# A change to a kernel

A Trainium2 kernel in raw Bass. Each change is traced through the code before it is run; then its result is given, and at the end why.

## The inputs

From the reference program:

~~~python
D_MODEL = 1024
BATCH = 1
SEQ = 1024
DEPTH = 1
CHUNK = 64
Q_BLOCK = 128
FOX_HEAD_DIM = 64
FOX_WIDTH = D_MODEL // 2
FOX_HEADS = FOX_WIDTH // FOX_HEAD_DIM
MLSTM_HEAD_DIM = 128
MLSTM_WIDTH = D_MODEL - FOX_WIDTH
MLSTM_HEADS = MLSTM_WIDTH // MLSTM_HEAD_DIM
MIX_WIDTH = FOX_WIDTH + MLSTM_WIDTH
CONV_WIDTH = 4
D_FF = 2816
N_MOD = 9
EPS = 1e-6
IN_SIZES = (FOX_WIDTH, FOX_WIDTH, FOX_WIDTH, FOX_HEADS,
            MLSTM_WIDTH, MLSTM_WIDTH, MLSTM_WIDTH, MLSTM_WIDTH, MLSTM_HEADS, MLSTM_HEADS)
IN_COLS = sum(IN_SIZES)
kernel_name = 'hymba_fox_mlstm_macaron_adaln'
_drawn_inputs = setup_inputs
def setup_inputs(seed: int = 0) -> dict:
    key = jax.random.key(seed)
    ks = jax.random.split(key, 20)
    f32 = jnp.float32
    def dense(k, shape, fan_in):
        return jax.random.normal(k, shape, f32) * fan_in ** -0.5
    def small(k, shape, s=0.02):
        return jax.random.normal(k, shape, f32) * s
    L = DEPTH
    return {
        'x': jax.random.normal(ks[0], (BATCH, SEQ, D_MODEL), f32),
        'c': jax.random.normal(ks[1], (BATCH, D_MODEL), f32),
        'w_ada': dense(ks[2], (L, D_MODEL, N_MOD * D_MODEL), D_MODEL),
        'b_ada': small(ks[3], (L, N_MOD * D_MODEL)),
        'w_ffn1_in': dense(ks[4], (L, D_MODEL, 2 * D_FF), D_MODEL),
        'w_ffn1_out': dense(ks[5], (L, D_FF, D_MODEL), D_FF),
        'w_mix_in': dense(ks[6], (L, D_MODEL, IN_COLS), D_MODEL),
        'b_fox_f': jnp.linspace(1.0, 5.0, FOX_HEADS, dtype=f32)[None] + small(ks[7], (L, FOX_HEADS), 0.1),
        'b_m_i': small(ks[8], (L, MLSTM_HEADS), 0.1),
        'b_m_f': jnp.linspace(3.0, 6.0, MLSTM_HEADS, dtype=f32)[None] + small(ks[9], (L, MLSTM_HEADS), 0.1),
        'w_conv': dense(ks[10], (L, CONV_WIDTH, 2 * MLSTM_WIDTH), CONV_WIDTH),
        'b_conv': small(ks[11], (L, 2 * MLSTM_WIDTH)),
        'g_mhn': 1.0 + small(ks[12], (L, MLSTM_WIDTH)),
        'w_mix_out': dense(ks[13], (L, MIX_WIDTH, D_MODEL), MIX_WIDTH),
        'w_ffn2_in': dense(ks[14], (L, D_MODEL, 2 * D_FF), D_MODEL),
        'w_ffn2_out': dense(ks[15], (L, D_FF, D_MODEL), D_FF),
        'g_final': 1.0 + small(ks[16], (D_MODEL,)),
    }
def setup_inputs(seed=0):
    import zlib
    import numpy as np
    out = dict(_drawn_inputs(seed))
    spreads = {}
    factors = {'b_m_i': 64.0, 'b_conv': 8.0, 'g_mhn': 24.86, 'g_final': 2.836}
    for name, (base, spread) in spreads.items():
        noise = np.random.default_rng([zlib.crc32(name.encode()), seed]).standard_normal(out[name].shape)
        drawn = base * np.exp(spread * noise) if base else spread * noise
        out[name] = jnp.asarray(drawn.astype(out[name].dtype))
    for name, factor in factors.items():
        out[name] = (out[name] * factor).astype(out[name].dtype)
    return out
~~~

## The kernel

This version passes the check below. Parts that the changes do not touch are left out, as marked.

~~~python
from contextlib import ExitStack
import concourse.bass as bass
from concourse import mybir
F32 = mybir.dt.float32
F32R = mybir.dt.float32r
BF16 = mybir.dt.bfloat16
ALU = mybir.AluOpType
ACT = mybir.ActivationFunctionType
AX = mybir.AxisListType
P = 128
BANK = 512
EPS = 1e-6
NEG = -1e30
class Core:
    X, H_HI, H_LO = 0, 32, 64
    T1_HI, T2_HI, T2_LO, T4_HI = 0, 8, 16, 24
    W_RAW = (96, 140)
    RING_A, RING_B = 112, 156
# ... lines 19 to 25 stand in the diff
    def __init__(self, nc, ctx, x):
        self.nc, self.ctx, self.sems = nc, ctx, []
        self.S, self.D = x.shape[1], x.shape[2]
        self.KD = self.D // P
        self.NS = self.S // P
# ... lines 31 to 38 left out
        self.bank = ctx.enter_context(nc.psum_tensor("bank", [P, 8, BANK], F32))
        self.mod_rows = nc.dram_tensor("mod_rows", (9 * self.D,), F32, kind="Internal").ap()
    def sb(self, name, shape, dt=F32, ctx=None):
        return (ctx or self.ctx).enter_context(self.nc.sbuf_tensor(name, shape, dt))
    def at(self, name, shape, kb, dt=F32):
        return self.nc.alloc_sbuf_tensor_at(name, shape, dt, offset=self.origin + int(kb * 1024))
    def sem(self, name):
        self.sems.append(self.nc.alloc_semaphore(name=name))
        return self.sems[-1]
    def kept_sem(self, name):
        return self.nc.alloc_semaphore(name=name)
# ... lines 50 to 52 left out
        self.sems = []
    def mod(self, m):
        return self.mod_rows[m * self.D:(m + 1) * self.D].partition_broadcast(P)
class Norm:
    DVE_TILES = (5, 7)
    def __init__(self, core, tag, shift, scale1, junk, xn, first_bank, places=None):
# ... lines 59 to 71 left out
        self.hi_done = s(f"{tag}_hi_done")
        self.lo_done = s(f"{tag}_lo_done")
# ... lines 74 to 83 left out
    def inverse(self, pool, t):
        c = self.c
        pool.wait_ge(self.squared, t + 1)
        pool.tensor_scalar(c.rms[:, 1, t:t + 1], c.rms[:, 0, t:t + 1], 1.0 / c.D, EPS,
                           ALU.mult, ALU.add).then_inc(self.mean_done, 1)
        pool.wait_ge(self.mean_done, t + 1)
        pool.tensor_tensor(c.rms[:, 2, t:t + 1], c.rms[:, 1, t:t + 1], c.neg_half[:, t:t + 1],
                           ALU.pow).then_inc(self.rms_done, 1)
# ... lines 92 to 138 left out
    def turn_raw(self, pe, t):
# ... lines 140 to 142 left out
        if t >= 2:
            pe.wait_ge(self.lo_done, t - 1)
            pe.wait_ge(self.hi_done, t - 1)
        for half in range(2):
            for k in range(4):
                mm = pe.transpose(c.bank[:, self.bank_of(t) + half, k * P:(k + 1) * P],
# ... lines 149 to 155 stand in the diff
        four = [P, 4, BANK]
# ... lines 157 to 163 left out
        self.hi_done = {op: s(f"{tag}_{op}_hi_done") for op in self.OPS}
        self.lo_done = {op: s(f"{tag}_{op}_lo_done") for op in self.OPS}
        self.made = {op: s(f"{tag}_{op}_made") for op in ("t1", "t2", "t3", "t4")}
# ... lines 167 to 170 left out
    def source(self, op, k):
# ... lines 172 to 176 left out
    def hi(self, op, k):
# ... lines 178 to 181 left out
    def lo(self, op, k):
# ... lines 183 to 186 left out
    def cut_hi(self, act, op, ready=None):
        for k in range(4):
            if op in self.made:
                act.wait_ge(self.made[op], k + 1)
            if ready is not None:
                act.wait_ge(ready, k + 1)
            act.copy(self.hi(op, k), self.source(op, k)).then_inc(self.hi_done[op], 1)
    def cut_lo(self, eng, op, after=None):
        for k in range(4):
            eng.wait_ge(self.hi_done[op], k + 1)
            if after is not None:
                eng.wait_ge(self.made[after], k + 1)
            eng.tensor_tensor(self.lo(op, k), self.source(op, k), self.hi(op, k).bitcast(F32),
                              ALU.subtract).then_inc(self.lo_done[op], 1)
# ... lines 201 to 205 left out
            dve.tensor_tensor(self.source("t1", k), self.source("b12", k), self.source("b11", k),
                              ALU.subtract).then_inc(self.made["t1"], 1)
# ... lines 208 to 212 left out
            dve.tensor_tensor(self.source("t2", k), self.source("b22", k), self.source("t1", k),
                              ALU.subtract).then_inc(self.made["t2"], 1)
# ... lines 215 to 219 left out
            pool.tensor_tensor(self.source("t3", k), self.source("b22", k), self.source("b12", k),
                               ALU.subtract).then_inc(self.made["t3"], 1)
# ... lines 222 to 225 left out
            dve.tensor_tensor(self.source("t4", k), self.source("b21", k), self.source("t2", k),
                              ALU.subtract).then_inc(self.made["t4"], 1)
class InWeights:
    N, R = 14, 7
    def __init__(self, core, tag, buf, w_in):
        self.c, self.buf = core, buf
# ... lines 232 to 234 left out
        self.summed = core.kept_sem(f"{tag}_in_summed")
        self.hi_done, self.lo_done = core.kept_sem(f"{tag}_in_hi_done"), core.kept_sem(f"{tag}_in_lo_done")
# ... lines 237 to 241 left out
    def block(self, b, g, f, k):
        return self.buf.raw_in[b % 2][:, g, f, 4 * k:4 * k + 4, :].rearrange("p k n -> p (k n)")
# ... lines 244 to 267 stand in the diff
            pool.wait_ge(self.summed, 8 * b + 3 + g)
            pool.tensor_tensor(self.block(b, g, 0, 0), self.buf.s1[:, g, :], self.block(b, g, 0, 0),
                               ALU.subtract).then_inc(self.summed, 1)
    def sum4(self, pool, b):
        for g in range(2):
            pool.wait_ge(self.lo_done, self.N * b + 3 + g)
            pool.wait_ge(self.summed, 8 * b + 5 + g)
            pool.tensor_tensor(self.block(b, g, 0, 1), self.block(b, g, 0, 1), self.block(b, g, 0, 0),
                               ALU.subtract).then_inc(self.summed, 1)
    def cut_hi(self, act, b, m, freed=None):
# ... lines 278 to 285 stand in the diff
    def cut_lo(self, pool, b, m):
        q = self.N * b + m
        pool.wait_ge(self.hi_done, q + 1)
        pool.tensor_tensor(self.lo(q), self.source(b, m), self.hi(q).bitcast(F32), ALU.subtract)\
            .then_inc(self.lo_done, 1)
class FfnBuffers:
    def __init__(self, core, w_ada):
# ... lines 293 to 299 left out
        self.s1 = c.at("ffn_s1", [P, 2, BANK], c.S_TEMP)
# ... lines 301 to 307 left out
        at = [c.SMALL]
# ... lines 309 to 314 left out
        self.bcol = small("b_ada_cols", [P, M * KD])
# ... lines 316 to 322 stand in the diff
        self.w_stage = c.at("ffn_w_stage", [P, 12, BANK], c.W_STAGE)
        op = lambda n, j, i: c.at(f"ffn_{n}{j}", [P, 2, BANK], c.OPS[j] + 4 * i, F32R)
        self.a_hi, self.a_lo = [op("a_hi", j, 0) for j in range(2)], [op("a_lo", j, 1) for j in range(2)]
        self.w_hi, self.w_lo = [op("w_hi", j, 2) for j in range(2)], [op("w_lo", j, 3) for j in range(2)]
# ... lines 327 to 333 left out
    def t_row(self, j):
        return self.t_low[:, j, :] if j < 3 else self.t_high[:, j - 3, :]
class Start:
    RING = 4
    STEPS = 8
    COLS = 896
    TILES = COLS // P
    def __init__(self, core, x, c_vec, w_ada, b_ada, buf, halved):
        self.c, self.x, self.c_vec, self.w_ada, self.b_ada, self.hv = core, x, c_vec, w_ada, b_ada, halved
        D = core.D
        self.M = w_ada.shape[2] // D
        self.acc = buf.lead_acc[:, :]
        self.ring = [buf.ada_ring[:, r, :] for r in range(self.RING)]
# ... lines 347 to 360 left out
        self.summed, self.cols_ready, self.cols_kept = s("ada_summed"), s("mod_cols_ready"), s("mod_cols_kept")
# ... lines 362 to 367 left out
    def load(self, sp, first_weights):
        KD, D = self.c.KD, self.c.D
# ... lines 370 to 529 left out
        at = slice((b - 1) * self.TILES + 2 * self.c.KD, b * self.TILES + 2 * self.c.KD)
# ... lines 531 to 549 left out
class FfnOut:
# ... lines 551 to 622 stand in the diff
    def wait_used(self, eng, n):
        p, j = divmod(n, self.J)
        if j == self.J - 1:
# ... lines 626 to 702 stand in the diff
            cols = slice(i * P, (i + 1) * P)
            a_hi, a_lo = self.op(self.buf.a_hi, n)[:, cols], self.op(self.buf.a_lo, n)[:, cols]
            w_hi, w_lo = self.op(self.buf.w_hi, n), self.op(self.buf.w_lo, n)
            dst, first = self.c.bank[:, bank, :], j == 0 and p in self.FRESH
            pe.matmul(dst, a_hi, w_hi, start=first, stop=False, skip_group_check=True)
            pe.matmul(dst, a_hi, w_lo, start=False, stop=False, skip_group_check=True)
            mm = pe.matmul(dst, a_lo, w_hi, start=False, stop=True, skip_group_check=True)
            if j == self.J - 1:
                mm.then_inc(self.y_ready, 1)
        if j < self.J - 1:
            mm.then_inc(self.used, 1)
    def evict(self, dve, p, i):
        at, d = self.ORDER.index(p), self.TARGET[p][1]
# ... lines 716 to 723 left out
    def add(self, dve, p, i):
        at, (h, d) = self.ORDER.index(p), self.TARGET[p]
        e, t = 4 * at + i, 4 * h + i
        part = self.c.xres[:, t, d * BANK:(d + 1) * BANK]
        dve.wait_ge(self.evicted, e + 1)
        dve.wait_ge(self.x_loaded[h], 64)
        dve.tensor_tensor(part, self.buf.tmp[:, e % 2, :], part, ALU.add).then_inc(self.added, 1)
    def final(self, t):
        return 4 * self.ORDER.index("p2" if t < 4 else "p4") + t % 4 + 1
def ffn(core, tag, buf, halved, weights, w_out, spill, x_dram, gate_row, next_mod=None, g_final=None, out=None,
# ... lines 734 to 739 stand in the diff
    p_ready = s("p_ready")
# ... lines 741 to 749 stand in the diff
    norm = Norm(core, tag + "n", buf.shift[:, :], buf.scale1[:, :], buf.junk[:, :], buf.xn, 0,
# ... lines 751 to 765 stand in the diff
            weights.load(sp, 1)
            for b in range(STEPS):
                rest = start and 1 <= b <= start.STEPS
# ... lines 769 to 775 stand in the diff
                if b + 2 < STEPS:
                    sp.wait_ge(weights.lo_done, N * (b + 1))
# ... lines 778 to 783 left out
                if b == LAST:
                    sp.wait_ge(weights.lo_done, N * STEPS)
                    for n in range(fo.EARLY):
# ... lines 787 to 797 stand in the diff
                    fo.load_a(sp, n)
                if n >= 3:
                    fo.load_w(sp, n)
                if n == 4:
                    sp.dma_start(buf.gate[:, :], core.mod(gate_row)).then_inc(fo.gate_loaded, 16)
                if n in fo.X_AT:
                    t = fo.X_AT.index(n)
                    sp.dma_start(core.xres[:, t, :], x_dram[t * P:(t + 1) * P, :])\
                        .then_inc(fo.x_loaded[t // 4], 16)
                if n == 44:
                    if next_mod is not None:
                        norm.load(sp, next_mod)
# ... lines 810 to 815 stand in the diff
                    sp.wait_ge(norm.scaled, t + 1)
# ... lines 817 to 819 left out
        def _(pool):
# ... lines 821 to 837 left out
            for b in range(1, STEPS):
                weights.sum13(pool, b)
                for m in range(N):
                    if m == 2:
                        weights.sum2(pool, b)
# ... lines 843 to 856 stand in the diff
        @block.scalar
        def _(act):
# ... lines 859 to 873 stand in the diff
                act.activation(part(0, i), part(0, i), ACT.Silu).then_inc(silu_done, 1)
# ... lines 875 to 892 left out
            for b in range(STEPS):
                for m in range(N):
# ... lines 895 to 897 left out
                        silu11(b)
# ... lines 899 to 910 stand in the diff
                fo.cut_hi(act, n)
                if 71 <= n < 75:
                    act.wait_ge(fo.added, fo.final(n - 71))
# ... lines 914 to 922 left out
        @block.vector
        def _(dve):
            def hidden11(b):
# ... lines 926 to 961 stand in the diff
                start.dve_modulate(dve, 0)
                halved.cut_lo(dve, "b11")
                halved.make_t1(dve, start.h_b12)
# ... lines 965 to 974 left out
            for b in range(STEPS):
# ... lines 976 to 997 left out
                if start and b == start.STEPS + 1:
                    start.dve_rows(dve)
                make_c22(b, 0)
# ... lines 1001 to 1026 stand in the diff
                if at >= 1 and j - 1 in fo.EVICT_AT[at == 6]:
                    fo.add(dve, fo.ORDER[at - 1], fo.EVICT_AT[at == 6].index(j - 1))
# ... lines 1029 to 1039 left out
            for t in range(NS + 2):
# ... lines 1041 to 1045 left out
                    if 3 <= t < 7:
                        scale_out(t + 1)
# ... lines 1048 to 1054 stand in the diff
        @block.tensor
        def _(pe):
            def product(b, m):
                q, g, i = N * b + m, m % 2, m // 2
                op, fresh = PRODUCTS[i], i in (0, 2, 4)
# ... lines 1060 to 1066 stand in the diff
                    pe.wait_ge(c21_made, 2 * b - 1 + g)
                if i == 3:
                    pe.wait_ge(u2_made, 2 * b + 1 + g)
# ... lines 1070 to 1078 stand in the diff
                    w_hi, w_lo = [w[:, k * P:(k + 1) * P] for w in (weights.hi(q), weights.lo(q))]
                    h_hi, h_lo = halved.hi(op, k), halved.lo(op, k)
# ... lines 1081 to 1086 left out
            for b in range(STEPS):
                for m in range(N):
                    product(b, m)
                    if start and m == 3 and 2 <= b <= start.STEPS + 1:
# ... lines 1091 to 1098 stand in the diff
class Chain:
    def __init__(self, eng, sem):
        self.eng, self.sem, self.base, self.done, self.per = eng, sem, 0, 0, 0
    def at(self, i):
        if isinstance(i, int) and i == 0:
            self.start, self.per = self.done, 0
        elif self.per == 0:
            self.per = self.done - self.start
        if not (isinstance(i, int) and i == 0):
            self.base, self.done = i * self.per, self.start
    def leave(self, n):
        self.base, self.done = 0, self.start + n * self.per
# ... lines 1111 to 1114 left out
class MixerStart:
    def __init__(self, core, w_mix_in, b_fox_f, b_m_i, b_m_f, w_conv, b_conv, g_mhn):
        KD = core.KD
        FH, MH, TAPS = b_fox_f.shape[1], b_m_i.shape[1], w_conv.shape[1]
        NG = FH + 2 * MH
        self.core, self.biases, self.w_conv, self.b_conv, self.g_mhn = (core, (b_fox_f, b_m_i, b_m_f), w_conv,
                                                                        b_conv, g_mhn)
# ... lines 1122 to 1126 left out
        self.w_hi = sb("w_hi", [P, 2, KD * P], F32R)
        self.w_lo = sb("w_lo", [P, 2, KD * P], F32R)
# ... lines 1129 to 1133 left out
        self.w_loaded = [s("w_loaded0"), s("w_loaded1")]
        self.w_hi_done = [s("w_hi_done0"), s("w_hi_done1")]
        self.w_lo_done = [s("w_lo_done0"), s("w_lo_done1")]
# ... lines 1137 to 1140 left out
    def w_load(self, sp, slot, c, src):
        if not (isinstance(c, int) and c == 0):
            sp.wait_ge(self.w_lo_done[slot], c)
        dst = self.raw_w[:, slot, :].rearrange("p (k n) -> p k n", n=src.shape[2])
# ... lines 1145 to 1152 left out
        dst = self.w_hi[:, slot, :] if dst is None else dst
# ... lines 1154 to 1158 left out
        with self.core.nc.allow_non_contiguous_dma(reason="16 gate columns"):
            sp.dma_start(self.gw_raw[:, :, 0:FH], w_in[:, :, COL_F:COL_F + FH]).then_inc(self.small_loaded, 16)
            sp.dma_start(self.gw_raw[:, :, FH:NG], w_in[:, :, COL_MG:COL_MG + 2 * MH]).then_inc(self.small_loaded, 16)
        for lo, hi, src in zip((0, FH, FH + MH), (FH, FH + MH, NG), self.biases):
# ... lines 1163 to 1165 left out
        for lo, hi, src in ((0, R0, self.w_conv.rearrange("a w (c p) -> (a w c) p", p=P)),
                            (R0, R1, self.b_conv.rearrange("a (c p) -> (a c) p", p=P)),
                            (R1, R1 + MH, self.g_mhn.rearrange("a (c p) -> (a c) p", p=P))):
# ... lines 1169 to 1171 left out
    def cut_hi(self, act):
        act.wait_ge(self.small_loaded, 16 * 8)
        act.copy(self.gw[:, :, 0, :], self.gw_raw[:, :, :]).then_inc(self.gw_hi_done, 1)
        self.w_cut_hi(act, 0, 0)
        self.w_cut_hi(act, 1, 0)
def mixer(core, ms, halved, ffn_weights, x_spill, w_mix_in, b_fox_f, b_m_i, b_m_f, w_conv, b_conv, g_mhn, w_mix_out,
          gate_row, next_mod):
    nc, KD, D, S, NS = core.nc, core.KD, core.D, core.S, core.NS
    FH, MH = b_fox_f.shape[1], b_m_i.shape[1]
# ... lines 1181 to 1195 left out
    raw_w, w_hi, w_lo, gw_raw, gw = ms.raw_w, ms.w_hi, ms.w_lo, ms.gw_raw, ms.gw
    gbias, const_rows = ms.gbias, ms.const_rows
    w_loaded, w_hi_done, w_lo_done, w_used = ms.w_loaded, ms.w_hi_done, ms.w_lo_done, ms.w_used
# ... lines 1199 to 1259 left out
    before = esb("before", [P, NS, FH])
# ... lines 1261 to 1297 left out
    over = ExitStack()
    RX = 3
# ... lines 1300 to 1306 left out
    norm = Norm(core, "mxn", shift[:, :], scale1[:, :], junk[:, :], [xn3[:, i, :] for i in range(RX)], 4)
# ... lines 1308 to 1313 left out
    def w_cut_lo(pool, slot, c, hi=None, lo=None):
        hi, lo = (w_hi[:, slot, :], w_lo[:, slot, :]) if hi is None else (hi, lo)
# ... lines 1316 to 1332 left out
        pe.matmul(dst, a_hi, b_hi, start=start, stop=False)
        pe.matmul(dst, a_hi, b_lo, start=False, stop=False)
        return pe.matmul(dst, a_lo, b_hi, start=False, stop=stop)
# ... lines 1336 to 1340 left out
    def by_token(pe, c, ready, before, done_already=lambda k, t: False):
# ... lines 1342 to 1371 left out
    with nc.Block() as block:
# ... lines 1373 to 1428 left out
        def _(pool):
# ... lines 1430 to 1477 left out
            for t in range(NS + 1):
                if t < NS:
# ... lines 1480 to 1488 stand in the diff
            link = Chain(act, act_step)
# ... lines 1490 to 2079 left out
def program(nc, x, c, w_ada, b_ada, w_ffn1_in, w_ffn1_out, w_mix_in, b_fox_f, b_m_i, b_m_f,
            w_conv, b_conv, g_mhn, w_mix_out, w_ffn2_in, w_ffn2_out, g_final, out):
    with ExitStack() as ctx:
# ... lines 2083 to 2089 stand in the diff
        ms = MixerStart(core, w_mix_in, b_fox_f, b_m_i, b_m_f, w_conv, b_conv, g_mhn)
        ffn(core, "f1", buf, halved, ffn1_weights, w_ffn1_out, hidden, x[0], 2, next_mod=3,
# ... lines 2092 to 2099 left out
def kernel(**inputs):
# ... lines 2101 to 2105 left out
    for name in _INS:
        a = np.ascontiguousarray(inputs[name])
        arrays[f"in_{name}"] = a
        args.append(nc.dram_tensor(f"in_{name}", a.shape, mybir.dt.from_np(a.dtype), kind="ExternalInput").ap())
    shape = inputs['x'].shape
    args.append(nc.dram_tensor("out_y", shape, F32, kind="ExternalOutput").ap())
# ... lines 2112 to 2114 left out
~~~

## The check

Each version is built for the chip and then run in the instruction-level simulator with its race detector on. The run must end, and the outputs must be finite and agree with the reference within bounds. A version can fail by a data race, a semaphore race, a deadlock, NaN or inf, wrong values, a read of memory that it has not written, or a refusal by the build. The simulator fills memory that was never written with NaN and refuses most reads of bytes that still belong to an earlier tile. The race detector takes semaphore waits and drains, with what follows from them, as order. Queue order serves between TensorE's matmuls and transposes, except in the row-tile case below; on another engine it does not order a compute instruction's write after an earlier compute instruction's read, whatever the distance. It also counts as data races, when nothing orders them, two engines on one PSUM bank and 32-partition quadrant, reads included; two matmuls from different row tiles of one tiling mode into one bank and quadrant; and two Pool instructions in which different Q7 cores both read or both write the same 16 partitions, the cores being counted from each operand's start partition. A wait on an engine's compute instruction covers its earlier compute instructions. Most reads of SBUF or PSUM bytes last written under another tensor's name are refused, padding included.

## Change 1, to the kernel above

~~~diff
--- before.py
+++ after.py
@@ -19,7 +19,7 @@
     T1_LO, T4_LO = 124, 132
     G, U, ADA, SMALL, S_TEMP = 172, 180, 188, 199, 203.125
     ADA_RING, LEAD_ACC, START_JUNK, START_XN = 32, 140, 148, 156
-    E, OPS, A_STAGE, W_STAGE = 96, (140, 156), 32, 64
+    OPS, A_STAGE, W_STAGE = (140, 156), 96, 64
     T_LOW, T_HIGH = 192, 172
     TMP, XN_A, GATE, SHIFT = 122.25, 126.25, 130.25, 134.25
     SCALE1, XN_B, XN_T, JUNK = 188, 199.125, 172, 203.125
@@ -149,7 +149,7 @@
                                   self.xn[t][:, (4 * half + k) * P:(4 * half + k + 1) * P], c.ident[:, :])
             mm.then_inc(self.turned, 1)
 class HalvedInput:
-    OPS = ("b11", "b21", "t2", "t3", "t1", "t4", "b22")
+    OPS = ("b11", "b21", "t2", "t3", "t1", "b22", "t4")
     def __init__(self, core):
         self.c = c = core
         self.raw = c.at("h_raw", [P, c.KD, c.S], c.H_LO)
@@ -244,24 +244,28 @@
     def source(self, b, m):
         g = m % 2
         return (self.block(b, g, 0, 0), self.block(b, g, 0, 1), self.block(b, g, 0, 0), self.block(b, g, 1, 0),
-                self.buf.s1[:, g, :], self.block(b, g, 1, 1), self.block(b, g, 0, 1))[m // 2]
+                self.buf.s1[:, g, :], self.block(b, g, 0, 1), self.block(b, g, 1, 1))[m // 2]
     def hi(self, q):
         i = q % self.R
         return self.buf.ring_a_hi[:, i, :] if i < 3 else self.buf.ring_b_hi[:, i - 3, :]
     def lo(self, q):
         i = q % self.R
         return self.buf.ring_a_lo[:, i, :] if i < 3 else self.buf.ring_b_lo[:, i - 3, :]
-    def sum13(self, pool, b):
+    def sum1(self, pool, b, g):
         pool.wait_ge(self.loaded[b % 2], 64 * (b // 2) + 64)
         if b:
             pool.wait_ge(self.lo_done, self.N * (b - 1) + 10)
+        pool.tensor_tensor(self.buf.s1[:, g, :], self.block(b, g, 1, 0), self.block(b, g, 1, 1), ALU.add)\
+            .then_inc(self.summed, 1)
+    def sum3(self, pool, b, g):
+        pool.wait_ge(self.summed, 8 * b + 1 + g)
+        pool.tensor_tensor(self.block(b, g, 1, 0), self.block(b, g, 0, 0), self.block(b, g, 1, 0),
+                           ALU.subtract).then_inc(self.summed, 1)
+    def sum13(self, pool, b):
         for g in range(2):
-            pool.tensor_tensor(self.buf.s1[:, g, :], self.block(b, g, 1, 0), self.block(b, g, 1, 1), ALU.add)\
-                .then_inc(self.summed, 1)
+            self.sum1(pool, b, g)
         for g in range(2):
-            pool.wait_ge(self.summed, 8 * b + 1 + g)
-            pool.tensor_tensor(self.block(b, g, 1, 0), self.block(b, g, 0, 0), self.block(b, g, 1, 0),
-                               ALU.subtract).then_inc(self.summed, 1)
+            self.sum3(pool, b, g)
     def sum2(self, pool, b):
         for g in range(2):
             pool.wait_ge(self.lo_done, self.N * b + 1 + g)
@@ -278,8 +282,8 @@
         q = self.N * b + m
         if m < 2:
             act.wait_ge(self.loaded[b % 2], 64 * (b // 2) + 64)
-        if m in (4, 5, 6, 7, 8, 9, 12, 13):
-            act.wait_ge(self.summed, 8 * b + {4: 5, 5: 6, 6: 3, 7: 4, 8: 1, 9: 2, 12: 7, 13: 8}[m])
+        if 4 <= m < 12:
+            act.wait_ge(self.summed, 8 * b + {4: 5, 5: 6, 6: 3, 7: 4, 8: 1, 9: 2, 10: 7, 11: 8}[m])
         if q >= self.R:
             act.wait_ge(freed, q - self.R + 1)
         act.copy(self.hi(q), self.source(b, m)).then_inc(self.hi_done, 1)
@@ -316,7 +320,6 @@
         self.mcol = small("mod_cols", [P, M * KD])
         self.mrow = small("mod_row_tiles", [(M - 2) * KD, P])
         self.ones = small("ada_ones", [P, 1])
-        self.e = c.at("ffn_e", [P, 11, BANK], c.E)
         self.t_low = c.at("ffn_t_low", [P, 3, BANK], c.T_LOW)
         self.t_high = c.at("ffn_t_high", [P, 8, BANK], c.T_HIGH)
         self.a_stage = c.at("ffn_a_stage", [P, 12, BANK], c.A_STAGE)
@@ -551,72 +554,49 @@
     ORDER = ("p1", "p5", "p6", "p3", "p7", "p2", "p4")
     X = ("p1", "p6", "p7", "p4")
     FRESH = ("p1", "p5", "p2")
-    A_BLOCKS = {"p1": ("a11",), "p5": ("a21", "a22"), "p6": (), "p3": ("a12",), "p7": ("a22",), "p2": ("a12",),
-                "p4": ("a22",)}
-    W_BLOCKS = {"p1": ("w11",), "p5": ("w12",), "p6": ("w22",), "p3": ("w22",), "p7": ("w11",), "p2": ("w21",),
-                "p4": ("w21",)}
+    A = ("a11", "s1", "s2", "s4", "s3", "a12", "a22")
+    W = {"p1": "w11", "p5": "w12", "p6": "w22", "p3": "w22", "p7": "w11", "p2": "w21", "p4": "w21"}
+    SUMS = ("p5", "p6", "p7", "p4")
     TARGET = {"p1": (0, 0), "p5": (1, 1), "p6": (0, 1), "p3": (0, 1), "p7": (1, 1), "p2": (0, 0), "p4": (1, 0)}
-    J, STAGES, RING, AHEAD = 11, 12, 4, 1
+    J, STAGES, RING = 11, 12, 4
     EARLY = 8
     EVICT_AT = ((3, 5, 7, 9), (2, 3, 4, 5))
-    X_AT = (5, 7, 9, 11, 23, 25, 27, 29)
+    X_AT = (5, 7, 9, 11, 13, 15, 17, 19)
     def __init__(self, core, tag, buf, w_out, spill):
         self.c, self.buf, self.spill = core, buf, spill
         self.w = w_out.rearrange("a f d -> (a f) d")
         s = lambda n: core.sem(f"{tag}_{n}")
         self.a_loaded = [s(f"a_loaded{i}") for i in range(self.STAGES)]
         self.w_loaded = [s(f"w_loaded{i}") for i in range(self.STAGES)]
-        self.a_summed, self.e_summed = s("a_summed"), s("e_summed")
-        self.w_summed_pool, self.w_summed_dve = s("w_summed_pool"), s("w_summed_dve")
-        self.hi_done, self.a_lo_done, self.w_lo_done = s("out_hi_done"), s("a_lo_done"), s("w_lo_done")
+        self.w_summed = s("w_summed")
+        self.hi_done, self.lo_done = s("out_hi_done"), s("out_lo_done")
         self.used, self.y_ready = s("out_used"), s("y_ready")
         self.evicted, self.added = s("y_evicted"), s("y_added")
         self.x_loaded = [s(f"res_loaded{h}") for h in range(2)]
         self.gate_loaded = s("gate_loaded")
         self.items = [(p, j) for p in self.ORDER for j in range(self.J)]
-        self.a_use, self.w_use = {}, {}
-        for uses, blocks in ((self.a_use, self.A_BLOCKS), (self.w_use, self.W_BLOCKS)):
-            for n, (p, j) in enumerate(self.items):
-                for i, block in enumerate(blocks[p]):
-                    uses[n, i] = len(uses)
-        self.a_item = {u: n for (n, i), u in self.a_use.items()}
-        self.w_item = {u: n for (n, i), u in self.w_use.items()}
     def n_of(self, p, j):
         return self.ORDER.index(p) * self.J + j
     def load_a(self, sp, n):
-        p, j = self.items[n]
-        for i, block in enumerate(self.A_BLOCKS[p]):
-            u = self.a_use[n, i]
-            if u >= self.STAGES:
-                sp.wait_ge(self.a_lo_done, self.a_item[u - self.STAGES] + 1)
-            f, t = int(block[2]) - 1, int(block[1]) - 1
-            dst = self.buf.e[:, j, :] if p == "p1" else self.buf.a_stage[:, u % self.STAGES, :]
-            sp.dma_start(dst, self.spill[f * self.J + j, :, t * BANK:(t + 1) * BANK])\
-                .then_inc(self.a_loaded[u % self.STAGES], 16)
+        if n >= self.STAGES:
+            sp.wait_ge(self.lo_done, 2 * (n - self.STAGES) + 1)
+        sp.dma_start(self.buf.a_stage[:, n % self.STAGES, :], self.spill[n, :, :])\
+            .then_inc(self.a_loaded[n % self.STAGES], 16)
     def load_w(self, sp, n):
         p, j = self.items[n]
-        for i, block in enumerate(self.W_BLOCKS[p]):
-            u = self.w_use[n, i]
-            if u >= self.STAGES:
-                sp.wait_ge(self.w_lo_done, self.w_item[u - self.STAGES] + 1)
-            f, d = int(block[1]) - 1, int(block[2]) - 1
-            dst = self.buf.t_row(j) if p == "p1" else self.buf.w_stage[:, u % self.STAGES, :]
-            r0 = (f * self.J + j) * P
-            sp.dma_start(dst, self.w[r0:r0 + P, d * BANK:(d + 1) * BANK])\
-                .then_inc(self.w_loaded[u % self.STAGES], 16)
-    def _stage(self, kind, n, i):
-        use, stage = (self.a_use, self.buf.a_stage) if kind == "a" else (self.w_use, self.buf.w_stage)
-        return stage[:, use[n, i] % self.STAGES, :]
-    def wait_loaded(self, eng, kind, n, i):
-        use, sems = (self.a_use, self.a_loaded) if kind == "a" else (self.w_use, self.w_loaded)
-        u = use[n, i]
-        eng.wait_ge(sems[u % self.STAGES], 16 * (u // self.STAGES) + 16)
+        if n >= self.STAGES:
+            sp.wait_ge(self.lo_done, 2 * (n - self.STAGES) + 2)
+        f, d = int(self.W[p][1]) - 1, int(self.W[p][2]) - 1
+        dst = self.buf.t_row(j) if p == "p1" else self.buf.w_stage[:, n % self.STAGES, :]
+        r0 = (f * self.J + j) * P
+        sp.dma_start(dst, self.w[r0:r0 + P, d * BANK:(d + 1) * BANK]).then_inc(self.w_loaded[n % self.STAGES], 16)
+    def wait_loaded(self, eng, sems, n):
+        eng.wait_ge(sems[n % self.STAGES], 16 * (n // self.STAGES) + 16)
     def a_source(self, n):
-        p, j = self.items[n]
-        return self.buf.e[:, j, :] if p in ("p1", "p6") else self._stage("a", n, 0)
+        return self.buf.a_stage[:, n % self.STAGES, :]
     def w_source(self, n):
         p, j = self.items[n]
-        return self.buf.t_row(j) if p in ("p1", "p5", "p6", "p4") else self._stage("w", n, 0)
+        return self.buf.t_row(j) if p in ("p1", "p5", "p6", "p4") else self.buf.w_stage[:, n % self.STAGES, :]
     def op(self, pair, n):
         i = n % self.RING
         return pair[i // 2][:, i % 2, :]
@@ -626,77 +606,41 @@
             eng.wait_ge(self.y_ready, 4 * p + 4)
         else:
             eng.wait_ge(self.used, (self.J - 1) * p + j + 1)
-    def dve_sums(self, dve, n):
+    def sum_w(self, dve, n):
+        if n >= len(self.items) or self.items[n][0] not in self.SUMS:
+            return
         p, j = self.items[n]
-        e, t = self.buf.e[:, j, :], self.buf.t_row(j)
-        if p == "p5":
-            for i in range(2):
-                self.wait_loaded(dve, "a", n, i)
-            s1 = self._stage("a", n, 0)
-            dve.tensor_tensor(s1, s1, self._stage("a", n, 1), ALU.add).then_inc(self.a_summed, 1)
-            dve.wait_ge(self.a_summed, j + 1)
-            dve.wait_ge(self.a_lo_done, self.n_of("p1", j) + 1)
-            dve.tensor_tensor(e, s1, e, ALU.subtract).then_inc(self.e_summed, 1)
-        elif p == "p3":
-            self.wait_loaded(dve, "a", n, 0)
-            dve.wait_ge(self.e_summed, j + 1)
-            s4 = self._stage("a", n, 0)
-            dve.tensor_tensor(s4, s4, e, ALU.subtract).then_inc(self.a_summed, 1)
-        elif p == "p7":
-            self.wait_loaded(dve, "a", n, 0)
-            s3 = self._stage("a", n, 0)
-            dve.tensor_tensor(s3, s3, e, ALU.subtract).then_inc(self.a_summed, 1)
-        if p in ("p6", "p4"):
-            self.wait_loaded(dve, "w", n, 0)
-            dve.wait_ge(self.w_lo_done, self.n_of("p5" if p == "p6" else "p7", j) + 1)
-            dve.tensor_tensor(t, self._stage("w", n, 0), t, ALU.subtract).then_inc(self.w_summed_dve, 1)
-    def pool_sums(self, pool, n):
-        p, j = self.items[n]
-        if p == "p5":
-            self.wait_loaded(pool, "w", n, 0)
-            pool.wait_ge(self.w_lo_done, self.n_of("p1", j) + 1)
-            t = self.buf.t_row(j)
-            pool.tensor_tensor(t, self._stage("w", n, 0), t, ALU.subtract).then_inc(self.w_summed_pool, 1)
-        elif p == "p7":
-            self.wait_loaded(pool, "w", n, 0)
-            pool.wait_ge(self.w_summed_dve, j + 1)
-            t3 = self._stage("w", n, 0)
-            pool.tensor_tensor(t3, self.buf.t_row(j), t3, ALU.subtract).then_inc(self.w_summed_pool, 1)
+        t, staged = self.buf.t_row(j), self.buf.w_stage[:, n % self.STAGES, :]
+        self.wait_loaded(dve, self.w_loaded, n)
+        before = self.ORDER[self.ORDER.index(p) - 1] if p != "p7" else "p6"
+        dve.wait_ge(self.lo_done, 2 * self.n_of(before if p != "p4" else "p7", j) + 2)
+        if p == "p7":
+            dve.tensor_tensor(staged, t, staged, ALU.subtract).then_inc(self.w_summed, 1)
+        else:
+            dve.tensor_tensor(t, staged, t, ALU.subtract).then_inc(self.w_summed, 1)
     def cut_hi(self, act, n):
         p, j = self.items[n]
-        if p in ("p1", "p2", "p4"):
-            self.wait_loaded(act, "a", n, 0)
-        elif p == "p6":
-            act.wait_ge(self.e_summed, j + 1)
-        else:
-            act.wait_ge(self.a_summed, {"p5": 0, "p3": 1, "p7": 2}[p] * self.J + j + 1)
+        self.wait_loaded(act, self.a_loaded, n)
         if n >= self.RING:
             self.wait_used(act, n - self.RING)
         act.copy(self.op(self.buf.a_hi, n), self.a_source(n)).then_inc(self.hi_done, 1)
-        if p in ("p1", "p3", "p2"):
-            self.wait_loaded(act, "w", n, 0)
-        elif p in ("p5", "p7"):
-            act.wait_ge(self.w_summed_pool, {"p5": 0, "p7": 1}[p] * self.J + j + 1)
+        if p in self.SUMS:
+            act.wait_ge(self.w_summed, self.SUMS.index(p) * self.J + j + 1)
         else:
-            act.wait_ge(self.w_summed_dve, {"p6": 0, "p4": 1}[p] * self.J + j + 1)
+            self.wait_loaded(act, self.w_loaded, n)
         act.copy(self.op(self.buf.w_hi, n), self.w_source(n)).then_inc(self.hi_done, 1)
-    def cut_a_lo(self, dve, n):
-        dve.wait_ge(self.hi_done, 2 * n + 1)
-        dve.tensor_tensor(self.op(self.buf.a_lo, n), self.a_source(n), self.op(self.buf.a_hi, n).bitcast(F32),
-                          ALU.subtract).then_inc(self.a_lo_done, 1)
-    def cut_w_lo(self, pool, n):
-        pool.wait_ge(self.hi_done, 2 * n + 2)
-        pool.tensor_tensor(self.op(self.buf.w_lo, n), self.w_source(n), self.op(self.buf.w_hi, n).bitcast(F32),
-                           ALU.subtract).then_inc(self.w_lo_done, 1)
-    def multiply(self, pe, n, in_product_out, in_steps):
+    def cut_lo(self, dve, n):
+        for i, (hi, lo, source) in enumerate(((self.buf.a_hi, self.buf.a_lo, self.a_source(n)),
+                                              (self.buf.w_hi, self.buf.w_lo, self.w_source(n)))):
+            dve.wait_ge(self.hi_done, 2 * n + 1 + i)
+            dve.tensor_tensor(self.op(lo, n), source, self.op(hi, n).bitcast(F32), ALU.subtract)\
+                .then_inc(self.lo_done, 1)
+    def multiply(self, pe, n):
         p, j = self.items[n]
         at = self.ORDER.index(p)
-        pe.wait_ge(self.a_lo_done, n + 1)
-        pe.wait_ge(self.w_lo_done, n + 1)
-        for i in (2, 3, 0, 1) if n == 0 else range(4):
+        pe.wait_ge(self.lo_done, 2 * n + 2)
+        for i in range(4):
             bank = (4 if p in self.X else 0) + i
-            if n == 0 and i < 2:
-                pe.wait_ge(in_product_out, in_steps + i - 1)
             if j == 0 and p not in ("p1", "p5"):
                 before = max(k for k in range(at) if (self.ORDER[k] in self.X) == (p in self.X))
                 pe.wait_ge(self.evicted, 4 * before + i + 1)
@@ -734,6 +678,7 @@
         start_in=None, after=None):
     nc, KD, D, NS = core.nc, core.KD, core.D, core.NS
     N, STEPS = weights.N, weights.steps
+    fo_operands = FfnOut.A
     LAST = STEPS - 1
     s = lambda n: core.sem(f"{tag}_{n}")
     halved.start(tag)
@@ -741,9 +686,9 @@
     s1_kept, g11_done, silu_done = s("s1_kept"), s("g11_done"), s("silu_done")
     u2_made, u3_made = s("u2_made"), s("u3_made")
     c22_made, c21_made, c12_made = s("c22_made"), s("c21_made"), s("c12_made")
-    h11_made, h22_made, h21_made, h12_made = s("h11_made"), s("h22_made"), s("h21_made"), s("h12_made")
-    h11_stored, h22_stored, h21_stored, h12_stored = (s("h11_stored"), s("h22_stored"), s("h21_stored"),
-                                                      s("h12_stored"))
+    made = {a: s(f"{a}_made") for a in fo_operands}
+    spilled = {a: s(f"{a}_spilled") for a in fo_operands}
+    a21_made = s("a21_made")
     stored = s("stored")
     fo = FfnOut(core, tag, buf, w_out, spill)
     start = Start(core, *start_in, buf, halved) if start_in else None
@@ -751,15 +696,18 @@
                 (0, 1, 0, 1, 2, 3, 4, 5))
     FIRST = 0 if start else 3
     C11, S1, U2, U3 = 0, 1, 2, 3
-    PRODUCTS = ("b11", "b21", "t2", "t3", "t1", "t4", "b22")
-    BANK_OF = (0, 0, 2, 2, 4, 2, 4)
+    PRODUCTS = HalvedInput.OPS
+    BANK_OF = (0, 0, 2, 2, 4, 4, 2)
     part = lambda which, i: (buf.g, buf.u)[which][:, i, :]
+    place = {"a11": part(1, C11), "a22": part(1, U3), "a12": part(1, C11), "s1": part(0, U2), "s2": part(0, C11),
+             "s3": part(1, U2), "s4": part(0, U3)}
     with nc.Block() as block:
         @block.sync
         def _(sp):
-            def store(b, made, i, f, t, done):
-                sp.wait_ge(made, b + 1)
-                sp.dma_start(spill[f * STEPS + b, :, t * BANK:(t + 1) * BANK], buf.u[:, i, :]).then_inc(done, 16)
+            def store(b, *operands):
+                for a in operands:
+                    sp.wait_ge(made[a], b + 1)
+                    sp.dma_start(spill[fo_operands.index(a) * STEPS + b, :, :], place[a]).then_inc(spilled[a], 16)
             if start:
                 start.load(sp, lambda: weights.load(sp, 0))
                 sp.wait_ge(start.cols_ready, 2)
@@ -769,7 +717,7 @@
                 if rest:
                     for k in range(3):
                         start.load_rest(sp, b, k)
-                store(b, h11_made, C11, 0, 0, h11_stored)
+                store(b, "a11")
                 if rest:
                     start.load_rest(sp, b, 3)
                     start.load_rest(sp, b, 4)
@@ -787,11 +735,9 @@
                         fo.load_a(sp, n)
                         if n < 3:
                             fo.load_w(sp, n)
-                store(b, h22_made, U3, 1, 1, h22_stored)
-                store(b, h21_made, S1, 1, 0, h21_stored)
-                store(b, h12_made, U2, 0, 1, h12_stored)
-            for done in (h11_stored, h22_stored, h21_stored, h12_stored):
-                sp.wait_ge(done, 16 * STEPS)
+                store(b, "a22", "s1", "s2", "s3", "a12", "s4")
+            for a in fo_operands:
+                sp.wait_ge(spilled[a], 16 * STEPS)
             sp.wait_ge(p_ready, N * STEPS)
             for n in range(len(fo.items)):
                 if n >= fo.EARLY:
@@ -810,6 +756,7 @@
                     else:
                         sp.dma_start(buf.scale1[:, :], g_final.partition_broadcast(P)).then_inc(norm.loaded, 16)
             if next_mod is not None:
+                sp.wait_ge(fo.lo_done, 2 * len(fo.items))
                 after.load(sp)
             else:
                 for t in range(NS):
@@ -843,14 +790,8 @@
                     if m == 4:
                         weights.sum4(pool, b)
                     weights.cut_lo(pool, b, m)
-            for n in range(len(fo.items)):
-                if n + fo.AHEAD < len(fo.items):
-                    fo.pool_sums(pool, n + fo.AHEAD)
-                fo.cut_w_lo(pool, n)
-                if 72 <= n < 76:
-                    norm.inverse(pool, n - 72)
             for t in range(NS + 1):
-                if 4 <= t < NS:
+                if t < NS:
                     norm.inverse(pool, t)
                 if t >= 1 and next_mod is not None:
                     norm.add_shift(pool, t - 1)
@@ -859,15 +800,13 @@
             def keep_s1(b, g):
                 act.wait_ge(p_ready, N * b + 1 + g)
                 if b:
-                    if g == 0:
-                        act.wait_ge(h21_made, b)
-                    else:
-                        act.wait_ge(h21_stored, 16 * b)
+                    act.wait_ge((made["a12"], c21_made)[g], (b, 2 * b)[g])
                 act.copy(part(g, S1), core.bank[:, g, :]).then_inc(s1_kept, 1)
             def silu11(b):
                 act.wait_ge(p_ready, N * b + 3)
                 if b:
-                    act.wait_ge(h11_made, b)
+                    act.wait_ge(spilled["s2"], 16 * b)
+                    act.wait_ge(made["s4"], b)
                 act.activation(part(0, C11), core.bank[:, 0, :], ACT.Silu).then_inc(g11_done, 1)
             def silu(b, i, made):
                 act.wait_ge(made, 2 * b + 1)
@@ -899,12 +838,12 @@
                     if m == 9:
                         silu(b, U3, c22_made)
                     if m == 11:
+                        silu(b, U2, c12_made)
+                    if m == 13:
                         silu(b, S1, c21_made)
-                    if m == 13:
-                        silu(b, U2, c12_made)
                     next_op(b, m)
                     if b == 0 and m in (1, 3, 5, 7):
-                        halved.cut_hi(act, {1: "t3", 3: "t1", 5: "t4", 7: "b22"}[m])
+                        halved.cut_hi(act, {1: "t3", 3: "t1", 5: "b22", 7: "t4"}[m])
                     if b == LAST and m in (11, 13):
                         fo.cut_hi(act, (m - 11) // 2)
             for n in range(2, len(fo.items)):
@@ -926,36 +865,46 @@
                 dve.wait_ge(p_ready, N * b + 4)
                 dve.wait_ge(g11_done, b + 1)
                 if b:
-                    dve.wait_ge(h11_stored, 16 * b)
-                dve.tensor_tensor(part(1, C11), core.bank[:, 1, :], part(0, C11), ALU.mult).then_inc(h11_made, 1)
+                    dve.wait_ge(spilled["a12"], 16 * b)
+                dve.tensor_tensor(part(1, C11), core.bank[:, 1, :], part(0, C11), ALU.mult).then_inc(made["a11"], 1)
             def sum_onto(b, m, g, bank, src, dst, made):
                 dve.wait_ge(p_ready, N * b + m + 1)
                 dve.tensor_tensor(dst, core.bank[:, bank + g, :], src, ALU.add).then_inc(made, 1)
             def make_u2(b, g):
                 dve.wait_ge(s1_kept, 2 * b + 1 + g)
-                if b and g == 0:
-                    dve.wait_ge(h12_made, b)
-                if b and g == 1:
-                    dve.wait_ge(h12_stored, 16 * b)
+                if b:
+                    dve.wait_ge(spilled[("s1", "s3")[g]], 16 * b)
+                    dve.wait_ge(made["s2"], b)
                 sum_onto(b, 4 + g, g, 2, part(g, S1), part(g, U2), u2_made)
             def make_u3(b, g):
-                if b and g == 0:
-                    dve.wait_ge(h22_made, b)
-                if b and g == 1:
-                    dve.wait_ge(h22_stored, 16 * b)
+                if b:
+                    dve.wait_ge(spilled[("s4", "a22")[g]], 16 * b)
                 sum_onto(b, 6 + g, g, 2, part(g, S1), part(g, U3), u3_made)
             def make_c22(b, g):
                 dve.wait_ge(u3_made, 2 * b + 1 + g)
                 sum_onto(b, 8 + g, g, 4, part(g, U3), part(g, U3), c22_made)
-            def make_c21(b, g):
-                sum_onto(b, 10 + g, g, 2, part(g, S1), part(g, S1), c21_made)
             def make_c12(b, g):
                 dve.wait_ge(u2_made, 2 * b + 1 + g)
-                sum_onto(b, 12 + g, g, 4, part(g, U2), part(g, U2), c12_made)
-            def hidden(b, i, nth, c_made, made):
+                sum_onto(b, 10 + g, g, 4, part(g, U2), part(g, U2), c12_made)
+            def make_c21(b, g):
+                if g == 1:
+                    dve.wait_ge(made["s3"], b + 1)
+                    dve.wait_ge(spilled["a11"], 16 * b + 16)
+                sum_onto(b, 12 + g, g, 2, part(g, S1), part(g, (S1, C11)[g]), c21_made)
+            def hidden(b, i, dst, nth, c_made, done):
                 dve.wait_ge(silu_done, 3 * b + nth)
                 dve.wait_ge(c_made, 2 * b + 2)
-                dve.tensor_tensor(part(1, i), part(1, i), part(0, i), ALU.mult).then_inc(made, 1)
+                dve.tensor_tensor(part(1, dst), part(1, dst), part(0, i), ALU.mult).then_inc(done, 1)
+            def sums123(b):
+                for op, in0, in1, how, after in (("s1", part(1, U2), part(1, U3), ALU.add, (a21_made, made["a22"])),
+                                                 ("s2", place["s1"], part(1, C11), ALU.subtract, (made["s1"],)),
+                                                 ("s3", part(1, C11), part(1, U2), ALU.subtract, (made["s2"],))):
+                    for sem in after:
+                        dve.wait_ge(sem, b + 1)
+                    dve.tensor_tensor(place[op], in0, in1, how).then_inc(made[op], 1)
+            def sum4(b):
+                dve.wait_ge(made["a12"], b + 1)
+                dve.tensor_tensor(place["s4"], place["a12"], place["s2"], ALU.subtract).then_inc(made["s4"], 1)
             if start:
                 start.dve_lead(dve)
                 start.dve_cols(dve, 0)
@@ -1001,26 +950,25 @@
                 make_c22(b, 1)
                 if rest:
                     start.dve_rest(dve, b, 4)
-                hidden(b, U3, 1, c22_made, h22_made)
-                make_c21(b, 0)
-                make_c21(b, 1)
+                hidden(b, U3, U3, 1, c22_made, made["a22"])
+                make_c12(b, 0)
+                make_c12(b, 1)
                 if rest:
                     start.dve_rest(dve, b, 5)
-                hidden(b, S1, 2, c21_made, h21_made)
-                make_c12(b, 0)
+                hidden(b, U2, U2, 2, c12_made, a21_made)
+                sums123(b)
+                make_c21(b, 0)
                 if b == LAST:
-                    fo.dve_sums(dve, 0)
-                    fo.dve_sums(dve, 1)
-                    fo.cut_a_lo(dve, 0)
-                make_c12(b, 1)
+                    fo.cut_lo(dve, 0)
+                make_c21(b, 1)
                 if rest:
                     start.dve_rest(dve, b, 6)
                     start.dve_rest(dve, b, 7)
-                hidden(b, U2, 3, c12_made, h12_made)
+                hidden(b, S1, C11, 3, c21_made, made["a12"])
+                sum4(b)
             for n in range(1, len(fo.items)):
-                if n + fo.AHEAD < len(fo.items):
-                    fo.dve_sums(dve, n + fo.AHEAD)
-                fo.cut_a_lo(dve, n)
+                fo.sum_w(dve, n + 1)
+                fo.cut_lo(dve, n)
                 at, j = divmod(n, fo.J)
                 if at >= 1 and j in fo.EVICT_AT[at == 6]:
                     fo.evict(dve, fo.ORDER[at - 1], fo.EVICT_AT[at == 6].index(j))
@@ -1048,7 +996,7 @@
                 else:
                     if 2 <= t < NS:
                         if t == 4:
-                            dve.wait_ge(fo.w_lo_done, len(fo.items))
+                            dve.wait_ge(fo.lo_done, 2 * len(fo.items))
                         norm.scale(dve, t)
                     if t >= 2:
                         norm.keep_lo(dve, t - 2)
@@ -1060,7 +1008,7 @@
                 dst = core.bank[:, BANK_OF[i] + g, :]
                 pe.wait_ge(weights.lo_done, q + 1)
                 if i == 0 and b:
-                    pe.wait_ge((g11_done, h11_made)[g], b)
+                    pe.wait_ge((g11_done, made["a11"])[g], b)
                 if i == 1:
                     pe.wait_ge(s1_kept, 2 * b + 1 + g)
                 if i == 2 and b:
@@ -1070,9 +1018,9 @@
                 if i == 4 and b:
                     pe.wait_ge(c12_made, 2 * b - 1 + g)
                 if i == 5:
+                    pe.wait_ge(c22_made, 2 * b + 1 + g)
+                if i == 6:
                     pe.wait_ge(u3_made, 2 * b + 1 + g)
-                if i == 6:
-                    pe.wait_ge(c22_made, 2 * b + 1 + g)
                 for k in range(4):
                     if b == 0 and g == 0:
                         pe.wait_ge(halved.lo_done[op], k + 1)
@@ -1091,8 +1039,11 @@
                         start.pe_rest(pe, b - 1)
                     if start and m == 7 and b == start.STEPS + 1:
                         start.pe_finish(pe)
+            pe.wait_ge(c12_made, 2 * STEPS)
             for n in range(len(fo.items)):
-                fo.multiply(pe, n, c12_made, 2 * STEPS)
+                if n == fo.J:
+                    pe.wait_ge(c21_made, 2 * STEPS)
+                fo.multiply(pe, n)
             if next_mod is not None:
                 for t in range(NS):
                     norm.turn(pe, t)
@@ -1480,9 +1431,12 @@
                     norm.inverse(pool, t)
                 if t >= 1:
                     norm.add_shift(pool, t - 1)
-            ffn_weights.sum13(pool, 0)
-            for m in range(3):
-                ffn_weights.cut_lo(pool, 0, m)
+                if t in (1, 2):
+                    ffn_weights.sum1(pool, 0, t - 1)
+                if t in (3, 4):
+                    ffn_weights.sum3(pool, 0, t - 3)
+                if t in (5, 6, 7):
+                    ffn_weights.cut_lo(pool, 0, t - 5)
             ffn_weights.sum2(pool, 0)
         @block.scalar
         def _(act):
@@ -2083,7 +2037,7 @@
         core = Core(nc, ctx, x)
         buf = FfnBuffers(core, w_ada)
         halved = HalvedInput(core)
-        hidden = nc.dram_tensor("hidden", (w_ffn1_out.shape[1] // P, P, core.S), F32, kind="Internal").ap()
+        hidden = nc.dram_tensor("hidden", (7 * w_ffn1_out.shape[1] // (2 * P), P, BANK), F32, kind="Internal").ap()
         x_spill = nc.dram_tensor("x_spill", (core.S, core.D), F32, kind="Internal").ap()
         ffn1_weights = InWeights(core, "f1", buf, w_ffn1_in)
         ffn2_weights = InWeights(core, "f2", buf, w_ffn2_in)
~~~

### Trace

1. Hunks in order.
 - Constants: `E` goes; `A_STAGE` moves from 32 to 96 KiB.
 - `HalvedInput.OPS` and `InWeights.source` swap the last two products; `cut_hi` remaps its `summed` waits.
 - `sum13` splits into `sum1`/`sum3`; `buf.e` goes.
 - `FfnOut`: A operands come ready-made from DRAM as 77 items; Pool's share goes; DVE does `sum_w` and both lo cuts under one `lo_done`.
 - `ffn`: new `made`/`spilled` semaphores and `place` slots in `buf.g`/`buf.u`; the stores, silu order, DVE sums and PE waits change; `after.load` gets a wait; Pool runs `norm.inverse` in one loop.
 - Mixer Pool interleaves ffn2's sums with its norm; `hidden` is reshaped.

2. Shapes and algebra. `hidden` is 7*2816/256 = 77 rows of [128, 512]. The store index is `fo_operands.index(a) * STEPS + b` with STEPS 11; the load index is n = 11*position + j. `A` lists operands in `ORDER`, so they agree. The removed stores put C11, U3, S1, U2 at (f,t) = (0,0), (1,1), (1,0), (0,1): a11, a22, a12, a21. The new sums are s1 = a21+a22, s2 = s1-a11, s3 = a11-a21, s4 = a12-s2. The old p7 used a22-s2, which equals a11-a21. The `sum_w` formulas match the old ones (w12-w11, w22-t, t-w11, w21-t). Values hold.

3. Input product swap. b22 is now i=5 with block(0,1), where `sum4` writes; t4 is i=6 with raw block(1,1). `cut_hi` waits 7 and 8 at m=10, 11, which are `sum4`'s increments. Banks: i=5 goes to 4 and waits `c22_made`; i=6 goes to 2 and waits `u3_made`. In the next step i=2 waits `c21_made` (last reader of bank 2) and i=4 waits `c12_made` (last reader of bank 4). `c12` reads bank 4 at m=10, 11 and `c21` reads bank 2 at m=12, 13, as printed. No open bank conflict.

4. Slot reuse, where DVE queue order does not cover a write after a read. Take b=3.
 - `silu11` writes g[C11]; it held s2, read by its DMA and `sum4`. Waits: `spilled["s2"]` 48, `made["s4"]` 3.
 - `hidden11` writes u[C11], which held a12. It waits `spilled["a12"]` 48; the read by `sum4` is covered through `g11_done`.
 - `make_u2` writes g[U2] and u[U2], which held s1 and s3. It waits their spills and `made["s2"]`.
 - `make_u3` waits the spills of s4 and a22; s1's read of u[U3] lies before `made["s2"]`.
 - `keep_s1` waits `made["a12"]` 3 for g[S1], `c21_made` 6 for u[S1].
 At b=0 the `if b` guards skip fresh slots only.

5. Inside one step. s1 overwrites g[U2], last read by the a21 multiply: `a21_made` is waited. s2 overwrites g[C11], read by `hidden11`: the wait on `made["s1"]` covers earlier DVE work. s3 overwrites u[U2], read by s1: `made["s2"]` follows it. `make_c21(b, 1)` overwrites u[C11], read by s2, s3 and the a11 DMA: `made["s3"]` b+1 and `spilled["a11"]` 16*b+16. s4 overwrites g[U3], read by the a22 multiply, an earlier instruction than the awaited `made["a12"]`. Silu order is U3, U2, S1, matching nth 1, 2, 3. Each `spilled` semaphore has one DMA in flight, since the slot's next writer waits for it.

6. Does the SP order deadlock? a11 is stored early in the step, before the `lo_done` wait for the next weights, so `make_c21(b, 1)` can proceed. The other stores come after that wait, but step b's DVE work needs none of them; only step b+1 does. In printed lines no cycle closes.

7. `a_stage` at 96..120 overlaps raw slot 0 (96..112, used by step 10) and ring A (112..124). Early loads n=0..7 fill 96..112 after `weights.lo_done, N * STEPS` = 154, which follows every hi and lo cut. Stages 8..11 (112..120) load after `p_ready` 154. Are DRAM rows 0..7 written by then? `store(10, "a11")` waited `made["a11"]` 11; before it DVE had passed `spilled["a11"]` 160 in `make_c21(9, 1)`. Rows 0..9 have landed. `TMP` starts at 122.25, above 120.

8. `FfnOut` counts. Item 12 reuses stage 0: A waits `lo_done` 1, W waits 2, the increments of item 0. `w_loaded[0]` reaches 32 for n=12, matching `16 * (n // 12) + 16`. `sum_w(11)` runs at n=10 and waits `lo_done` 2; p4 waits p7's lo, so t is not overwritten while p7's sum reads it. `w_summed` index: p5 0..10, p6 11..21, p7 22..32, p4 33..43, in issue order. The last trip, `sum_w(77)`, returns at once.

9. Ring overlap at the seam. Item 2's hi cut writes 156..158 and 164..166, ring B slot 0, read by PE at m=10. ACT had passed `c21_made` 21 in the m=13 silu, so products through m=12 are over. Item 3's lo writes reach slot 3 (m=13), but DVE comes after `make_c21(10, 1)`, which waits that product.

10. PE seam. p1 uses banks 4..7: `c12_made, 2 * STEPS` first. p5 uses 0..3: `c21_made` 22 at n == 11 covers banks 2, 3, and earlier DVE work covers 0, 1. t_high (172..188, over g/u) is loaded only after every `spilled` reaches 176; `made["s4"]` stands behind the last.

11. Tail. `norm.scale` at t == 4 waits `lo_done` 154 before XN_T at 172. `keep_lo` may write where w_stage lay; if it waits on transposes, these follow PE's last `lo_done` wait, though its own waits are left out. `after.load` waits `lo_done` 154, so new DMA writes cannot meet a_stage reads; a_stage is now used until p4. Pool's `inverse(0..3)` moves, yet each still waits `squared`, and `add_shift(t-1)` follows `inverse(t)` as before.

12. Mixer. `summed` counts stay in order: sum1 at t=1, 2, sum3 at t=3, 4 waiting 1 and 2, then three lo cuts at t=5..7, all inside NS + 1 = 9 trips. Two questions stay open, as the lines are left out: whether ACT cuts ffn2's hi before anything needing Pool's `inverse(6)`, and whether `ffn_s1` at 203.125 and ring A's lo are free of mixer tensors that early. The place of the t4 and b22 lo cuts at b=0 is also left out. No printed line shows a clash.

13. Weighing. Every printed access closes. The riskiest new one is `make_c21(b, 1)` writing u[C11], closed by `dve.wait_ge(made["s3"], b + 1)` and the a11 spill wait. The residue is the earlier Pool work in the mixer: a race or a deadlock if unseen lines disagree. The forecast is a pass, with a data race as the next possibility.

Verdict before the run: it passes the check (chance of passing: 77 in 100).

### Result

The version passed the check. It also gave the right result on a Trainium2 chip.

## Why change 1 passed

A near version failed with a data race:

~~~text
RaceCondition: Single-core race (core 0)
WRITE(mx_raw_w) without proper synchronization with prior op WRITE(ffn_a_stage_71) that updates f1_a_loaded0 to 112, but this WRITE only waited on f1_a_loaded0 >= 96. Both are SDMA packets (numbered per (queue, engine) ring, over the whole run, in the order their producers registered them): prior is packets on HWDGE queue of SP (qSPDynamicHW) engines 0,1,2,3,4,5,6,7,8,9,10,11,12,13,14,15 (#359 on engine 0); current is packets on HWDGE queue of SP (qSPDynamicHW) engines 0,1,2,3,4,5,6,7,8,9,10,11,12,13,14,15 (#377 on engine 0): same ring (engine 0), but no packet from #359 up to (not including)  [cut]
[cut]
~~~

From that version to this one:

~~~diff
--- before.py
+++ after.py
@@ -757,4 +757,5 @@
                         sp.dma_start(buf.scale1[:, :], g_final.partition_broadcast(P)).then_inc(norm.loaded, 16)
             if next_mod is not None:
+                sp.wait_ge(fo.lo_done, 2 * len(fo.items))
                 after.load(sp)
             else:
~~~

The place where it could most easily have broken is the seam into the mixer: `after.load(sp)` starts new DMA writes over `a_stage`, now at 96 KiB and staging operands for all 77 items. The line that keeps it right is `sp.wait_ge(fo.lo_done, 2 * len(fo.items))`, that is 154. ACT cuts item 72 only after `a_loaded0` reaches 112, and DVE's cut follows `hi_done`, so 154 covers that load's landing as well as its reads.

The near version lacks this one line. SP's last waits there come from item 76 in `load_a` and `load_w`: `lo_done` 129 and 130, covering items up to 64. In stage 0 that includes item 60, for which `a_loaded0` is 96; item 72 makes it 112. The message gives exactly these two numbers for WRITE(mx_raw_w) after WRITE(ffn_a_stage_71).

The rule comes from the skill page on DMA: two DMAs on one queue or engine are not ordered where the earlier one writes the shared bytes, and a wait that covers its completion ties them. The message agrees: the same ring did not help.

Before the change `after.load` needed no such wait: `A_STAGE` stood at 32, and `E`, at 96, was loaded only for p1 and last read in p7, at item 54 at the latest. SP's last `a_lo_done` wait there was 65.

The trace in hindsight. Step 11 decided it: "`after.load` waits `lo_done` 154, so new DMA writes cannot meet a_stage reads". It names the reads. The near version's message names the staging load itself, a write; the same wait covers that, because ACT's `hi_done` chain stands on `a_loaded`. Step 13 ranked `make_c21(b, 1)` as riskiest, while the run points at the seam. Step 12 rested on left-out lines (ACT's order in the mixer, the tensors over `ffn_s1` and ring A, the t4 and b22 lo cuts), and parts of steps 6 and 11 on unseen waits; the simulator pass settles these for the checker, and the chip run shows a right result there.

To carry over. When a staging buffer moves to an address that a later phase loads, and stays in use to the last item, work out the highest item that the issuing queue's last wait covers, and check that the next phase's first DMA waits for the final staging loads and their readers; sharing a ring does not order them.
